# Differential attention: squares of the last head's output moved into the trailing slots

A Trainium2 kernel in raw Bass, reviewed for correctness before it was run.

## The reference

~~~python
import math
import jax, jax.numpy as jnp
from jax import lax
import numpy as np
D_MODEL = 1024
BATCH = 1
SEQ = 1024
DEPTH = 2
N_MIXERS = 2
ROPE_THETA = 500000.0
NORM_EPS = 1e-6
Q_BLOCK = 128
MLA_HEADS = 16
MLA_Q_LORA = 384
MLA_KV_LORA = 256
MLA_NOPE = 64
MLA_ROPE = 32
MLA_V = 64
MLA_QK = MLA_NOPE + MLA_ROPE
MLA_DOWN = MLA_Q_LORA + MLA_KV_LORA + MLA_ROPE
DIFF_HEADS = 8
DIFF_HEAD_DIM = 64
DIFF_V = 2 * DIFF_HEAD_DIM
DIFF_ROPE = DIFF_HEAD_DIM // 4
DIFF_QK_WIDTH = DIFF_HEADS * 2 * DIFF_HEAD_DIM
DIFF_V_WIDTH = DIFF_HEADS * DIFF_V
DIFF_QKV = 2 * DIFF_QK_WIDTH + DIFF_V_WIDTH
D_FF = 2816
CONV_WIDTH = 3
N_MLA_LAYERS = (DEPTH + N_MIXERS - 1) // N_MIXERS
N_DIFF_LAYERS = DEPTH // N_MIXERS
kernel_name = 'hybrid_mla_diffattn_convffn_encoder'
def rmsnorm(x, g=None):
    x32 = x.astype(jnp.float32)
    y = x32 * lax.rsqrt(jnp.mean(x32 * x32, axis=-1, keepdims=True) + NORM_EPS)
    if g is not None:
        y = y * g.astype(jnp.float32)
    return y.astype(x.dtype)
def rope_cos_sin(positions, rot_dim):
    inv_freq = ROPE_THETA ** (-jnp.arange(0, rot_dim, 2, dtype=jnp.float32) / rot_dim)
    ang = positions.astype(jnp.float32)[..., None] * inv_freq
    return jnp.cos(ang), jnp.sin(ang)
def apply_rope(x, cos, sin):
    extra = x.ndim - cos.ndim
    shp = cos.shape[:2] + (1,) * extra + cos.shape[-1:]
    c, s = cos.reshape(shp), sin.reshape(shp)
    half = x.shape[-1] // 2
    x32 = x.astype(jnp.float32)
    x1, x2 = x32[..., :half], x32[..., half:]
    return jnp.concatenate([x1 * c - x2 * s, x2 * c + x1 * s], axis=-1).astype(x.dtype)
def to_blocks(t):
    b, s = t.shape[:2]
    t = t.reshape((b, s // Q_BLOCK, Q_BLOCK) + t.shape[2:])
    return jnp.moveaxis(t, 1, 0)
def from_blocks(t):
    t = jnp.moveaxis(t, 0, 1)
    return t.reshape((t.shape[0], t.shape[1] * t.shape[2]) + t.shape[3:])
def mla_mixer(h, cos, sin, w_down, q_norm_g, kv_norm_g, w_uq, w_ukv, w_o):
    b, s, _ = h.shape
    down = h @ w_down
    c_q, c_kv, k_rope = jnp.split(down, [MLA_Q_LORA, MLA_Q_LORA + MLA_KV_LORA], axis=-1)
    q = (rmsnorm(c_q, q_norm_g) @ w_uq).reshape(b, s, MLA_HEADS, MLA_QK)
    q_nope = q[..., :MLA_NOPE]
    q_rope = apply_rope(q[..., MLA_NOPE:], cos, sin)
    kv = (rmsnorm(c_kv, kv_norm_g) @ w_ukv).reshape(b, s, MLA_HEADS, MLA_NOPE + MLA_V)
    k_nope, v = kv[..., :MLA_NOPE], kv[..., MLA_NOPE:]
    k_rope = apply_rope(k_rope, cos, sin)
    scale = MLA_QK ** -0.5
    def block(qb):
        qn, qr = qb
        sc = (jnp.einsum('bqhd,bkhd->bhqk', qn, k_nope)
              + jnp.einsum('bqhr,bkr->bhqk', qr, k_rope))
        p = jax.nn.softmax(sc.astype(jnp.float32) * scale, axis=-1).astype(v.dtype)
        return jnp.einsum('bhqk,bkhd->bqhd', p, v)
    o = from_blocks(lax.map(block, (to_blocks(q_nope), to_blocks(q_rope))))
    return o.reshape(b, s, MLA_HEADS * MLA_V) @ w_o
def diff_mixer(h, cos, sin, layer_idx, w_qkv, lam_q1, lam_k1, lam_q2, lam_k2, w_o):
    b, s, _ = h.shape
    q, k, v = jnp.split(h @ w_qkv, [DIFF_QK_WIDTH, 2 * DIFF_QK_WIDTH], axis=-1)
    q = q.reshape(b, s, DIFF_HEADS, 2, DIFF_HEAD_DIM)
    k = k.reshape(b, s, DIFF_HEADS, 2, DIFF_HEAD_DIM)
    v = v.reshape(b, s, DIFF_HEADS, DIFF_V)
    q = jnp.concatenate([apply_rope(q[..., :DIFF_ROPE], cos, sin), q[..., DIFF_ROPE:]], axis=-1)
    k = jnp.concatenate([apply_rope(k[..., :DIFF_ROPE], cos, sin), k[..., DIFF_ROPE:]], axis=-1)
    lam_init = 0.8 - 0.6 * math.exp(-0.3 * layer_idx)
    f32 = jnp.float32
    lam = (jnp.exp(jnp.sum(lam_q1.astype(f32) * lam_k1.astype(f32)))
           - jnp.exp(jnp.sum(lam_q2.astype(f32) * lam_k2.astype(f32))) + lam_init)
    scale = DIFF_HEAD_DIM ** -0.5
    def block(qb):
        sc = jnp.einsum('bqhcd,bkhcd->bhcqk', qb, k).astype(f32) * scale
        p = jax.nn.softmax(sc, axis=-1)
        a = (p[:, :, 0] - lam * p[:, :, 1]).astype(v.dtype)
        return jnp.einsum('bhqk,bkhe->bqhe', a, v)
    o = from_blocks(lax.map(block, to_blocks(q)))
    o = (rmsnorm(o) * (1.0 - lam_init)).astype(h.dtype)
    return o.reshape(b, s, DIFF_V_WIDTH) @ w_o
def conv_ffn(h, w_up, conv_w, conv_b, w_down):
    u = h @ w_up
    pad = CONV_WIDTH // 2
    u = lax.conv_general_dilated(
        u, conv_w[:, None, :].astype(u.dtype), window_strides=(1,), padding=((pad, pad),),
        dimension_numbers=('NWC', 'WIO', 'NWC'), feature_group_count=2 * D_FF) + conv_b
    g, val = jnp.split(u, 2, axis=-1)
    return (jax.nn.silu(g) * val) @ w_down
def setup_inputs(seed: int = 0) -> dict:
    key = jax.random.key(seed)
    ks = jax.random.split(key, 24)
    f32 = jnp.float32
    def dense(k, lead, fan_in, fan_out):
        return jax.random.normal(k, lead + (fan_in, fan_out), f32) * fan_in ** -0.5
    def gain(k, shape):
        return 1.0 + 0.02 * jax.random.normal(k, shape, f32)
    na, nb = (N_MLA_LAYERS,), (N_DIFF_LAYERS,)
    return {
        'x': jax.random.normal(ks[0], (BATCH, SEQ, D_MODEL), f32),
        'positions': jnp.broadcast_to(jnp.arange(SEQ, dtype=jnp.int32), (BATCH, SEQ)),
        'attn_norm_g': gain(ks[1], (DEPTH, D_MODEL)),
        'ffn_norm_g': gain(ks[2], (DEPTH, D_MODEL)),
        'final_norm_g': gain(ks[3], (D_MODEL,)),
        'mla_w_down': dense(ks[4], na, D_MODEL, MLA_DOWN),
        'mla_q_norm_g': gain(ks[5], na + (MLA_Q_LORA,)),
        'mla_kv_norm_g': gain(ks[6], na + (MLA_KV_LORA,)),
        'mla_w_uq': dense(ks[7], na, MLA_Q_LORA, MLA_HEADS * MLA_QK),
        'mla_w_ukv': dense(ks[8], na, MLA_KV_LORA, MLA_HEADS * (MLA_NOPE + MLA_V)),
        'mla_w_o': dense(ks[9], na, MLA_HEADS * MLA_V, D_MODEL),
        'diff_w_qkv': dense(ks[10], nb, D_MODEL, DIFF_QKV),
        'diff_lam_q1': 0.1 * jax.random.normal(ks[11], nb + (DIFF_HEAD_DIM,), f32),
        'diff_lam_k1': 0.1 * jax.random.normal(ks[12], nb + (DIFF_HEAD_DIM,), f32),
        'diff_lam_q2': 0.1 * jax.random.normal(ks[13], nb + (DIFF_HEAD_DIM,), f32),
        'diff_lam_k2': 0.1 * jax.random.normal(ks[14], nb + (DIFF_HEAD_DIM,), f32),
        'diff_w_o': dense(ks[15], nb, DIFF_V_WIDTH, D_MODEL),
        'ffn_w_up': dense(ks[16], (DEPTH,), D_MODEL, 2 * D_FF),
        'ffn_conv_w': jax.random.normal(ks[17], (DEPTH, CONV_WIDTH, 2 * D_FF), f32) * CONV_WIDTH ** -0.5,
        'ffn_conv_b': 0.02 * jax.random.normal(ks[18], (DEPTH, 2 * D_FF), f32),
        'ffn_w_down': dense(ks[19], (DEPTH,), D_FF, D_MODEL),
    }
def reference(x, positions, attn_norm_g, ffn_norm_g, final_norm_g,
              mla_w_down, mla_q_norm_g, mla_kv_norm_g, mla_w_uq, mla_w_ukv, mla_w_o,
              diff_w_qkv, diff_lam_q1, diff_lam_k1, diff_lam_q2, diff_lam_k2, diff_w_o,
              ffn_w_up, ffn_conv_w, ffn_conv_b, ffn_w_down):
    cos_a, sin_a = rope_cos_sin(positions, MLA_ROPE)
    cos_b, sin_b = rope_cos_sin(positions, DIFF_ROPE)
    for i in range(DEPTH):
        h = rmsnorm(x, attn_norm_g[i])
        j = i // N_MIXERS
        if i % N_MIXERS == 0:
            x = x + mla_mixer(h, cos_a, sin_a, mla_w_down[j], mla_q_norm_g[j], mla_kv_norm_g[j],
                              mla_w_uq[j], mla_w_ukv[j], mla_w_o[j])
        else:
            x = x + diff_mixer(h, cos_b, sin_b, i, diff_w_qkv[j], diff_lam_q1[j], diff_lam_k1[j],
                               diff_lam_q2[j], diff_lam_k2[j], diff_w_o[j])
        x = x + conv_ffn(rmsnorm(x, ffn_norm_g[i]), ffn_w_up[i], ffn_conv_w[i], ffn_conv_b[i],
                         ffn_w_down[i])
    return rmsnorm(x, final_norm_g)
_drawn_inputs = setup_inputs
def setup_inputs(seed=0):
    import zlib
    import numpy as np
    out = dict(_drawn_inputs(seed))
    spreads = {}
    factors = {'final_norm_g': 26.928,
     'mla_q_norm_g': 8.0,
     'mla_kv_norm_g': 8.0,
     'diff_lam_k2': 146.992,
     'ffn_norm_g': 8.0,
     'diff_lam_q1': 14.074,
     'diff_lam_k1': 38.126,
     'diff_lam_q2': 25.392,
     'ffn_conv_b': 8.0,
     'diff_w_qkv': 3.197,
     'diff_w_o': 3.214}
    for name, (base, spread) in spreads.items():
        noise = np.random.default_rng([zlib.crc32(name.encode()), seed]).standard_normal(out[name].shape)
        drawn = base * np.exp(spread * noise) if base else spread * noise
        out[name] = __import__('jax').numpy.asarray(drawn.astype(out[name].dtype))
    for name, factor in factors.items():
        out[name] = (out[name] * factor).astype(out[name].dtype)
    return out
~~~

## The kernel before

This version passed the check below.

Parts that the change does not touch are left out, as marked.

~~~python
import math
from contextlib import ExitStack
import numpy as np
import concourse.bass as bass
from concourse import mybir
F32 = mybir.dt.float32
F32R = mybir.dt.float32r
I32 = mybir.dt.int32
ACT = mybir.ActivationFunctionType
ALU = mybir.AluOpType
AX_X = mybir.AxisListType.X
P = 128
D_MODEL = 1024
SEQ = 1024
HALF = 512
KT = D_MODEL // P
QT = SEQ // P
NORM_EPS = 1e-6
ROPE_THETA = 500000.0
MLA_HEADS, MLA_NOPE, MLA_ROPE, MLA_V = 16, 64, 32, 64
MLA_QK = MLA_NOPE + MLA_ROPE
MLA_Q_LORA, MLA_KV_LORA = 384, 256
CQ, CKV = MLA_Q_LORA // P, MLA_KV_LORA // P
MLA_UNITS = CQ + CKV + 1
MLA_SCALE = MLA_QK ** -0.5
DIFF_HEADS, DIFF_DIM = 8, 64
DIFF_V = 2 * DIFF_DIM
DIFF_ROPE = DIFF_DIM // 4
DIFF_SCALE = DIFF_DIM ** -0.5
DIFF_LAYER = 1
LAM_INIT = 0.8 - 0.6 * math.exp(-0.3 * DIFF_LAYER)
D_FF = 2816
FT = D_FF // P
GROUPS = FT // 2
V_ATTN_G, V_FFN_G, V_FINAL_G = 0, 2 * KT, 4 * KT
V_CQ_G = 5 * KT
V_CKV_G = V_CQ_G + CQ
V_CONV_W = V_CKV_G + CKV
V_CONV_B = V_CONV_W + 2 * 3 * 2 * FT
V_COLS = V_CONV_B + 2 * 2 * FT
KB = 1024
HX_AT = 28928
HX_HI_AT, HX_LO_AT = HX_AT, HX_AT + 56 * KB
X_IN_AT = HX_LO_AT + 56 * KB
RAW_AT = X_IN_AT + 32 * KB
SUMS_AT = RAW_AT + 8 * KB
LOCAL_HI_AT = SUMS_AT + 6 * KB
LOCAL_LO_AT = LOCAL_HI_AT + 6 * KB
PARTS_AT = LOCAL_LO_AT + 6 * KB
CONV_AT = PARTS_AT + 6 * KB
WARM_AT = CONV_AT + 8 * KB
X_OUT_AT = HX_AT + 64 * KB
LATENT_KEY_AT = 69376
LATENT_AT = 155392
LATENT_FACTOR_AT = LATENT_AT + 20 * KB
VALUE_HI_AT = 179968
VALUE_LO_AT = VALUE_HI_AT + 8 * KB
LATENT_STAT_AT = VALUE_LO_AT + 8 * KB
THIRD_RAW_AT = X_IN_AT - 4 * KB
THIRD_HI_AT = WARM_AT + 512
C_IDENT, C_PAIR, C_ROPE = 0, P, 2 * P
C_COLS = C_ROPE + 4
_TWO_PI = 2.0 * math.pi
# ... lines 64 to 70 left out
PI_SAFE = 3.1415925
# ... lines 72 to 105 left out
def norm_square(act, nm, k):
    if nm.x_ready:
        nm.x_ready(act, k)
    need(act, nm.sq_added, k - len(nm.sq) + 1)
    act.activation(nm.sq[k % len(nm.sq)], nm.x(k), ACT.Square).then_inc(nm.sq_ready, 1)
def norm_root(act, nm):
    act.wait_ge(nm.mean_ready, 1)
    act.activation(nm.stat[:], nm.stat[:], ACT.Sqrt).then_inc(nm.root_ready, 1)
def norm_high(act, nm, k, half):
    i = nm.step_no(k, half)
# ... lines 116 to 126 left out
def norm_add(dve, nm, k):
    dve.wait_ge(nm.sq_ready, k + 1)
    if k == 0:
        ins = dve.tensor_copy(nm.acc, nm.sq[0])
# ... lines 131 to 162 left out
def norm_pool(pool, nm, between=None):
    for i, (k, half) in enumerate(nm.steps):
        if between and i == nm.n:
            between()
        if k % 2 == 0:
            norm_low(pool, nm, k, half, nm.lo_even)
def norm_sum(pe, nm, ones, added=None):
    pe.wait_ge(nm.sq_added, nm.n if added is None else added)
    for t in range(QT):
        mm = pe.matmul(nm.psum_sum[:, t:t + 1], nm.acc[:, t * P:(t + 1) * P], ones[:, 0:1],
                       start=(t == 0), stop=(t == QT - 1), skip_group_check=True)
    mm.then_inc(nm.sq_summed, 1)
def norm_sum_halves(pe, nm, ones, others, left):
    last = nm.sq[(nm.n - 1) % len(nm.sq)]
    parts = ((nm.acc, 1, nm.sq_added, others), (nm.acc, 0, nm.sq_added, left), (last, 1, nm.sq_ready, None))
# ... lines 178 to 194 left out
class Unscaled:
    EARLY_LOWS, EARLY_ADDS = 4, 4
# ... lines 197 to 212 left out
def unscaled_square(act, u, k):
    if k >= len(u.places):
        act.wait_ge(u.nm.sq_added, max(1, k - len(u.places)))
    act.activation(u.place(k), u.x[:, k, :], ACT.Square).then_inc(u.nm.sq_ready, 1)
def unscaled_add(eng, u, n):
    eng.wait_ge(u.nm.sq_ready, n + 1)
    if n == 1:
        ins = eng.tensor_tensor(u.total, u.place(0), u.place(1), ALU.add)
# ... lines 221 to 314 left out
EARLY_SPLITS, EARLY_PRODUCTS = 5, 2
def project_phase(nc, tag, x, hh, hl, w_dram, cst, ones, attn_dram, outputs, x_dram, spill_dram, nm, out_norm, slots,
                  ahead, acc=None, early=None):
    with ExitStack() as c:
        def sb(name, shape, dt):
            return c.enter_context(nc.sbuf_tensor(tag + name, shape, dt))
        def sem(name):
            return nc.alloc_semaphore(name=tag + name)
# ... lines 323 to 328 left out
        if acc is None:
            acc = [c.enter_context(nc.psum_tensor(f"{tag}acc{s}", [P, SEQ], F32)) for s in range(2)]
# ... lines 331 to 337 left out
        total = c.enter_context(nc.psum_tensor(tag + "total", [P, SEQ], F32))
# ... lines 339 to 342 left out
        if normed:
            scaled = [nc.alloc_sbuf_tensor_at(f"{tag}scaled{i}", [P, SEQ], F32, offset=RAW_AT + 4 * SEQ * i)
                      for i in range(3)]
            rstd = c.enter_context(nc.psum_tensor(tag + "rstd", [P, SEQ], F32))
# ... lines 347 to 369 left out
        def _(act):
# ... lines 371 to 377 left out
            def square(m):
                act.wait_ge(out_added, m + 1)
                act.activation(sq[m % 2][:], out_norm.x(m), ACT.Square).then_inc(out_norm.sq_ready, 1)
            def split(m):
                split_high(act, slots[m % 3], m // 3)
# ... lines 383 to 392 left out
            for half in range(2):
                cols = slice(half * HALF, (half + 1) * HALF)
                act.wait_ge(out_added, KT + half)
                act.activation(sq[1][:, cols], out_norm.x(KT - 1)[:, cols], ACT.Square).then_inc(out_norm.sq_ready, 1)
            norm_root(act, out_norm)
        @block.gpsimd
# ... lines 399 to 406 left out
        def _(dve):
# ... lines 408 to 427 left out
            def add_square(m, cols=slice(0, SEQ)):
                dve.wait_ge(out_norm.sq_ready, m + 1)
                dve.wait_ge(out_norm.sq_added, m + 1)
                dve.tensor_tensor(sq_acc[:, cols], sq_acc[:, cols], sq[m % 2][:, cols], ALU.add) \
# ... lines 432 to 491 left out
PAIRS = FT
HIGH_AT = {B11: 0, B21: 1, B22: 2, T3: 6, T2: 8, T1: 9, T4: 12}
LOW_AT = {B22: 3, B11: 4, B21: 5, T3: 7, T2: 10, T1: 11, T4: 13}
# ... lines 495 to 506 left out
FIRST_BLOCKS = ("S4", "S2", "S1", "A11", "A12")
PRODUCT_OF = {"A11": "P1", "A12": "P2", "S4": "P3", "A22": "P4", "S1": "P5", "S2": "P6", "S3": "P7"}
class UpBlocks:
    def __init__(self, nc, layer, spaces):
        def at(name, shape, dt, offset):
            return nc.alloc_sbuf_tensor_at(f"up{layer}_{name}", shape, dt, offset=offset)
        def sem(name):
            return nc.alloc_semaphore(name=f"up{layer}_{name}")
# ... lines 515 to 573 left out
def ffn_phase(nc, layer, x, x_out, x_dram, y_dram, up_dram, down_dram, vecs, cst, ones, nm, out_norm, unscaled, blocks, spaces,
              ahead):
    tag = f"ffn{layer}_"
    with ExitStack() as c:
        def at(name, shape, dt, offset):
            return nc.alloc_sbuf_tensor_at(tag + name, shape, dt, offset=offset)
        def sem(name):
            return nc.alloc_semaphore(name=tag + name)
# ... lines 582 to 588 left out
        ps = c.enter_context(nc.psum_tensor(tag + "ps", [P, 8 * HALF], F32))
        def bank(i):
            return ps[:, i * HALF:(i + 1) * HALF]
        BANK_A, BANK_C = (0, 2), (1, 3)
        BANK_D, BANK_F, BANK_B, BANK_E = range(4, 8)
        DOWN_BANKS = (0, 1, 6, 7, 2, 3, 4, 5)
# ... lines 595 to 597 left out
        ADDS, NACC = 2 * KT, 8
# ... lines 599 to 642 left out
        T_STEPS = [(t, q) for t in (T1, T2, T3, T4) for q in range(2)]
# ... lines 644 to 735 left out
        def _(act):
# ... lines 737 to 842 left out
            for n in range(2 * KT):
                k, cols = n // 2, slice(n % 2 * HALF, (n % 2 + 1) * HALF)
                act.wait_ge(acc_added, ADDS * (GROUPS - 1) + n + 1)
                need(act, out_norm.sq_added, n - 3)
                act.activation(sq[:, k % 2, cols], x_out[:, k, cols], ACT.Square).then_inc(out_norm.sq_ready, 1)
            norm_root(act, out_norm)
        @block.gpsimd
        def _(pool):
# ... lines 851 to 899 left out
            for n in range(2 * KT - 1):
                k, cols = n // 2, slice(n % 2 * HALF, (n % 2 + 1) * HALF)
                pool.wait_ge(out_norm.sq_ready, n + 1)
                if k == 0:
                    ins = pool.tensor_copy(sq[:, 2, cols], sq[:, 0, cols])
# ... lines 905 to 1087 left out
def mla_down_phase(nc, x, hh, hl, down_dram, x_dram, pos_dram, vecs_dram, consts_dram, table_dram, vecs, cst, ones, lat, table,
                   raw, factor, acc, nkv, value, slots, ahead):
    tag = "mdn_"
    with ExitStack() as c:
        def sb(name, shape, dt):
            return c.enter_context(nc.sbuf_tensor(tag + name, shape, dt))
        def sem(name):
            return nc.alloc_semaphore(name=tag + name)
        def psum(name, cols):
            return c.enter_context(nc.psum_tensor(tag + name, [P, cols], F32))
# ... lines 1098 to 1123 left out
        UNIT_USE = ((0, 0), (1, 0), (2, 0), (1, 1), (0, 1), (1, 2))
# ... lines 1125 to 1128 left out
        def _(sp):
# ... lines 1130 to 1140 left out
            sp.wait_ge(x_lo, KT)
            sp.wait_ge(nm.sq_ready, KT)
            sp.dma_start(r.pos, pos_dram.partition_broadcast(P)).then_inc(pos_loaded, 16)
            sp.wait_ge(slots[2].used, 1)
# ... lines 1145 to 1205 left out
        def _(pool):
# ... lines 1207 to 1211 left out
            pool.wait_ge(x_lo, KT)
            pool.wait_ge(nm.sq_ready, KT)
            rope_pool(pool, r, table, tables)
            for k in (0, 2):
# ... lines 1216 to 1221 left out
        def _(dve):
            def scale_unit(m):
                dve.wait_ge(unit_taken, m + 1)
                dve.tensor_tensor(raw[:, m, :], raw[:, m, :], factor[:], ALU.mult).then_inc(unit_scaled, 1)
            dve.memset(ones[:], 1.0).then_inc(ones_set, 1)
            for k in range(KT):
                dve.wait_ge(x_hi, k + 1)
# ... lines 1229 to 1313 left out
class ValueWeights:
    def __init__(self, nc, source):
        def sem(name):
            return nc.alloc_semaphore(name="values_" + name)
# ... lines 1318 to 1330 left out
def mla_attention_phase(nc, lat, table, q_dram, key_dram, cst, outputs, s_ps, factor, nkv, value, wq, wk, proj_ready, ahead, early):
    tag = "mat_"
    LAG_T, LAG_V = 2, 5
    HT = QT
    Q_PARTS = ({0: (0, 0, 2), 2: (0, 2, 3), 4: (1, 0, 2), 6: (1, 2, 3)}, {0: (0, 0, 3), 2: (1, 0, 3)})
    Q_SLOTS = ((2, 6), (0, 2))
    V_SLOTS, K_SLOTS, ODD_KEY_SLOT, Q_SPLIT, K_SPLIT = (0, 4), (4, 6), 1, 3, 5
    VALUE_UNITS = 2 * QT
    with ExitStack() as c:
        def sb(name, shape, dt):
            return c.enter_context(nc.sbuf_tensor(tag + name, shape, dt))
        def sem(name):
            return nc.alloc_semaphore(name=tag + name)
        def psum(name, cols):
            return c.enter_context(nc.psum_tensor(tag + name, [P, cols], F32))
# ... lines 1346 to 1412 left out
        def _(act):
# ... lines 1414 to 1441 left out
            def take_o(p):
                act.wait_ge(o_ready, p + 1)
                act.activation(o_part[0:64, :], o_ps[64:P, 0:2 * P], ACT.Copy).then_inc(o_part_done, 1)
            def head(h, parity, first, last):
                for t in range(HT):
# ... lines 1447 to 1659 left out
        def _(pe):
# ... lines 1661 to 1786 left out
            pairs(pe, head)
            for t in range(LAG_V - 1):
                slot(MLA_HEADS, 0, t, HT * MLA_HEADS + t, False, False, False)
def latent_attention(nc, space, weight_spaces, x_dram, pos_dram, vecs_dram, consts_dram, down_dram, q_dram, key_dram, value_dram, table_dram,
                     vecs, cst, ones, s_ps, ahead, early):
    def sem(name):
        return nc.alloc_semaphore(name=name)
# ... lines 1794 to 1799 left out
    with ExitStack() as c:
        def sb(name, shape, dt):
            return c.enter_context(nc.sbuf_tensor(name, shape, dt))
# ... lines 1803 to 1806 left out
        with nc.sbuf_tensor("mdn_hh", [P, KT, SEQ], F32R) as hh, nc.sbuf_tensor("mdn_hl", [P, KT, SEQ], F32R) as hl:
            raw = nc.alloc_sbuf_tensor_at("mdn_raw", [P, CQ + CKV, SEQ], F32, offset=LATENT_AT)
            factor = nc.alloc_sbuf_tensor_at("mdn_factor", [P, SEQ], F32, offset=LATENT_FACTOR_AT)
            mla_down_phase(nc, space, hh, hl, down_dram, x_dram, pos_dram, vecs_dram, consts_dram, table_dram, vecs, cst, ones, lat, table,
                           raw, factor, s_ps, nkv, value, slots, Ahead([wq[0], wk, wq[1]], [q_dram[0], key_dram[0], q_dram[1]]))
        mla_attention_phase(nc, lat, table, q_dram, key_dram, cst, space, s_ps, factor, nkv, value, wq, wk,
                            proj_ready, ahead, early)
def diff_attention_phase(nc, x, hh, hl, w_dram, table_dram, lam_dram, x_dram, attn_dram, vecs, cst, ones, nm, unscaled, pending,
                         o_norm, slots, proj_ready, ahead):
    tag = "dif_"
    LAG_V = 5
    HT = QT
    with ExitStack() as c:
        def sb(name, shape, dt):
            return c.enter_context(nc.sbuf_tensor(tag + name, shape, dt))
        def sem(name):
            return nc.alloc_semaphore(name=tag + name)
        def psum(name, cols):
            return c.enter_context(nc.psum_tensor(tag + name, [P, cols], F32))
# ... lines 1826 to 1838 left out
        p1 = [sb(f"p1{i}", [P, SEQ], F32) for i in range(2)]
        o_out = sb("o_out", [P, SEQ], F32)
        neg_max = sb("neg_max", [P, 4], F32)
        sum0, sum1 = sb("sum0", [P, 2 * HT], F32), sb("sum1", [P, 2], F32)
        inv1, ratio, eps_row = sb("inv1", [P, 2], F32), sb("ratio", [P, 2], F32), sb("eps_row", [P, HT], F32)
        through = sb("through", [P, 1], F32)
        lam, lam_prod = [plain[3][:, at:to].rearrange("p (i d) -> p i d", d=DIFF_DIM)
                         for at, to in ((0, 4 * DIFF_DIM), (4 * DIFF_DIM, 6 * DIFF_DIM))]
        lam_dot, neg_lam = sb("lam_dot", [P, 2], F32), sb("neg_lam", [P, 1], F32)
        s_ps = [psum(f"s{i}", SEQ) for i in range(2)]
        turn_ps = [psum(f"turn{i}", HALF) for i in range(2)]
        o_ps, proj_ps = psum("o", HALF), psum("proj", HALF)
        (scores_ready, max_ready, exp_done, inv_ready, ratio_ready, eps_ready, mixed) = [
            sem(n) for n in ("scores_ready", "max_ready", "exp_done", "inv_ready", "ratio_ready",
                             "eps_ready", "mixed")]
        (turned, pt_hi_done, pt_lo_done, o_ready, o_taken, o_stored, x_stored) = [
            sem(n) for n in ("turned", "pt_hi_done", "pt_lo_done", "o_ready", "o_taken", "o_stored",
                             "x_stored")]
        (proj_taken, v_hi_done, shuffled, cos_done, sine_done, rotated_ready, rot_hi, q_lo_done, k_lo_done) = [
# ... lines 1858 to 1864 left out
        nm.acc, nm.psum_sum, nm.psum_rstd = unscaled.total, s_ps[1][:, 0:QT], [s_ps[1][:]]
        first_out = (proj_ps[:], o_ps[:], s_ps[0][:, 0:HALF], s_ps[0][:, HALF:SEQ], proj_ps[:])
        def projected(h, use):
            return first_out[FIRST_BANK[use]] if isinstance(h, int) and h == 0 and use in FIRST_BANK else proj_ps[:]
        o_sq = v32
        first_v = WeightSlot(sem, "first_v", [o_out[:].rearrange("p (k m) -> p k m", m=P), v_hi[:, 0:KT, :], v_lo[:, 0:KT, :]])
        def v_tiles(use, parity):
            first = 4 if use == TURN1 else 8 * parity
            return slice(first, first + 4)
        def v_tile(k, parity):
            return k if k >= 4 else 8 * parity + k
        o_sum = o_ps[:, 2 * P:2 * P + QT]
        K0, K1, Q0, V0, V1, Q1, TURN0, TURN1 = range(8)
        SECOND = (K1, Q1, V1)
        def bank(h, use):
            if isinstance(h, int) and h == 0 and use in FIRST_BANK:
                return FIRST_BANK[use]
            if isinstance(h, int) and h == DIFF_HEADS - 1 and use in LAST_BANK:
                return 8 * h + LAST_BANK[use]
            if use in (K0, K1):
                return 8 * h + (use - 2)
            if use in (TURN0, TURN1):
                alone = isinstance(h, int) and h == DIFF_HEADS - 1
                return 8 * h + (use if alone else use + 2)
            return 8 * h + use
        FIRST_BANK = {K0: 0, Q0: 1, K1: 2, V0: 3, V1: 4}
        LAST_BANK = {Q1: 4, V1: 5}
        ROT = {K0: 0, K1: 1, Q0: 2, Q1: 3}
# ... lines 1893 to 1896 left out
        SWAP_HALVES = [i ^ (DIFF_ROPE // 2) for i in range(32)]
        def pairs(eng, head):
            head(0, 0, True, False)
            head(1, 1, False, False)
            with eng.Fori(1, DIFF_HEADS // 2 - 1) as i:
                head(2 * i, 0, False, False)
                head(2 * i + 1, 1, False, False)
            head(DIFF_HEADS - 2, 0, False, False)
            head(DIFF_HEADS - 1, 1, False, True)
        def every_slot(eng, slot):
            def head(h, parity, first, last):
                for t in range(HT):
                    slot(h, parity, t, HT * h + t, first, True, not last)
            pairs(eng, head)
            for t in range(LAG_V - 1):
                slot(DIFF_HEADS, 0, t, HT * DIFF_HEADS + t, False, False, False)
        def next_is_last(h):
            return isinstance(h, int) and h == DIFF_HEADS - 2
        block = c.enter_context(nc.Block())
        @block.sync
        def _(sp):
            def load(w, n, h, part):
                load_weight(sp, w, n, w_dram[bass.ds(3 * h + part, 1)].rearrange("a p k m -> (a p) k m"))
            def store(h):
                sp.wait_ge(o_taken, 4 * h + 4)
                sp.dma_start(attn_dram[bass.ds(h, 1)].rearrange("a p t -> (a p) t"), o_out[:]) \
                  .then_inc(o_stored, 16)
            sp.dma_start(first_v.raw, w_dram[2]).then_inc(first_v.loaded, 16)
# ... lines 1925 to 1934 left out
            load(wkv, 3, 2, 1)
            with sp.Fori(1, DIFF_HEADS - 2) as h:
                load(wkv, 2 * h + 2, h + 1, 2)
                load(wq, h + 2, h + 2, 0)
                store(h - 1)
                load(wkv, 2 * h + 3, h + 2, 1)
            last = DIFF_HEADS - 1
            load(wkv, 2 * last, last, 2)
            for h in (last - 2, last - 1):
                store(h)
            ahead.load(sp, slots)
            store(last)
            sp.wait_ge(o_stored, 16 * DIFF_HEADS)
            sp.wait_ge(x_stored, 16)
        @block.scalar
        def _(act):
# ... lines 1951 to 1966 left out
            def high_parts(h, parity, use):
# ... lines 1968 to 1976 left out
                mm.then_inc(rot_hi, 1)
            def square_head(h):
                act.wait_ge(o_taken, 4 * h)
                act.activation(o_sq[:], o_out[:], ACT.Square).then_inc(o_norm.sq_ready, 1)
            def slot(h, parity, t, n, first, scores, more):
                if t == 4 and not first:
                    square_head(h)
                if scores:
                    for m in range(2):
                        col = 2 * (t % 2) + m
                        act.wait_ge(max_ready, 2 * n + (m + 1))
                        if m == 0:
                            need(act, turned, 2 * n - 2)
                        total = sum1[:, t % 2:t % 2 + 1] if m else sum0[:, parity * HT + t:parity * HT + t + 1]
                        act.activation((p0, p1)[m][t % 2][:], s_ps[m][:], ACT.Exp,
                                       bias=neg_max[:, col:col + 1], accum_out=total).then_inc(exp_done, 1)
                        if m == 0 and t == 3:
                            take_turned_v(h, parity, TURN0)
                    if more and t == 6:
                        high_parts(h + 1, 1 - parity, Q0)
                if t % 2 == 1 and not (first and t < LAG_V):
                    p, q0 = 4 * h + (t - LAG_V) // 2, ((t - LAG_V) // 2) % 4 * 2 * P
                    act.wait_ge(o_ready, p + 1)
                    if t == LAG_V:
                        need(act, o_stored, 16 * h)
                    act.activation(o_out[:, q0:q0 + 2 * P], o_ps[:, 0:2 * P], ACT.Copy).then_inc(o_taken, 1)
                if not (first and t == 0) and (scores or t == 0):
                    m, tm = n - 1, (t - 1) % HT
                    pair = 4 * h + (t - 1) // 2
                    if first and t == 1:
                        act.wait_ge(x_stored, 16)
                    elif tm % 2 == 0:
                        need(act, o_ready, pair - 1)
                    for half in range(2):
                        act.wait_ge(turned, 2 * m + (half + 1))
                        act.activation(pt_hi[(tm // 2) % 2][:, 4 * half:4 * half + 4, (tm % 2) * P:(tm % 2 + 1) * P],
                                       turn_ps[half][:].rearrange("p (k m) -> p k m", m=P),
                                       ACT.Copy).then_inc(pt_hi_done, 1)
                if not scores:
                    return
                if t == 6 and not more:
                    ahead.split_high(act, slots)
                if t == 2 and not more:
                    take(h, V1)
                if t == 0:
                    take(h, Q1, DIFF_SCALE)
                if t == 2:
                    high_parts(h, parity, Q1)
                if t == 3:
                    take_turned_v(h, parity, TURN1)
                if more:
                    if t == 1:
                        split_high(act, wq, h + 1, bank(h, Q1) + 1)
                        take(h + 1, K0)
                    if t == 2:
                        take(h + 1, K1)
                    if t == 3:
                        high_parts(h + 1, 1 - parity, K0)
                        split_high(act, wkv, 2 * h + 2, bank(h + 1, K1) + 1)
                    if t == 4:
                        high_parts(h + 1, 1 - parity, K1)
                        take(h + 1, Q0, DIFF_SCALE)
                    if t == 5 and not next_is_last(h):
# ... lines 2040 to 2045 left out
                cols = slice(half * HALF, (half + 1) * HALF)
                act.wait_ge(unscaled.last_added, half + 1)
                act.activation(hh[:, KT - 1, cols], x[:, KT - 1, cols], ACT.Copy,
                               scale=unscaled.gain(KT - 1)).then_inc(unscaled.last_hi, 1)
            for k in range(KT - 3, KT):
                unscaled_square(act, unscaled, k)
            split_high(act, first_v, 0)
            take(0, K0)
            take(0, Q0, DIFF_SCALE)
            norm_root(act, nm)
            for half in range(2):
                cols = slice(half * HALF, (half + 1) * HALF)
                act.wait_ge(nm.spread, half + 1)
                act.activation(factor[:, cols], s_ps[1][:, cols], ACT.Copy).then_inc(factor_done, 1)
            take(0, K1)
            high_parts(0, 0, K0)
            high_parts(0, 0, Q0)
            take(0, V0)
            high_parts(0, 0, K1)
            split_high(act, wkv, 1, bank(0, K1) + 1)
            take(0, V1)
            act.wait_ge(lam_step, 2)
            act.activation(lam_dot[:], lam_dot[:], ACT.Exp).then_inc(lam_exp, 1)
            every_slot(act, slot)
            square_head(DIFF_HEADS)
            act.wait_ge(sums_taken, DIFF_HEADS)
            act.activation(o_norm.stat[:], o_norm.stat[:], ACT.Sqrt).then_inc(o_norm.root_ready, 1)
        @block.gpsimd
        def _(pool):
            def by_cosine(h, use):
                pool.wait_ge(proj_taken, bank(h, use) + 1)
                need(pool, rotated_ready, turn_no(h, use) - 1)
                half = slice(HALF, SEQ) if use in SECOND else slice(0, HALF)
                pool.tensor_tensor(by_cos[:], plain[ROT[use]][:], cosine[:, half], ALU.mult).then_inc(cos_done, 1)
            def low_q(h, use):
                pool.wait_ge(rot_hi, turn_no(h, use))
                cols = slice(HALF, SEQ) if use == Q1 else slice(0, HALF)
                for m in range(2):
                    rows = slice(64 * m, 64 * m + 64)
                    pool.tensor_tensor(q_lo[rows, cols], rotated[ROT[use]][rows, :],
                                       q_hi[rows, m, cols].bitcast(F32), ALU.subtract) \
                        .then_inc(q_lo_done, 1)
                    pool.wait_ge(q_lo_done, 4 * h + (2 * (use == Q1) + m + 1))
            def scale_v(h, use, mixes=0):
                need(pool, mixed, mixes)
                half = slice(0, HALF) if use == V0 else slice(HALF, SEQ)
                pool.wait_ge(proj_taken, bank(h, use) + 1)
                pool.tensor_tensor(v32[:, half], v32[:, half], factor[:, half], ALU.mult).then_inc(v_scaled, 1)
            def slot(h, parity, t, n, first, scores, more):
# ... lines 2095 to 2131 left out
        def _(dve):
# ... lines 2133 to 2162 left out
            def take_sums(h, parity):
# ... lines 2164 to 2167 left out
                dve.wait_ge(eps_ready, h)
                dve.wait_ge(o_norm.sq_summed, h)
                dve.scalar_tensor_tensor(o_norm.stat[:, bass.ds(QT * h - QT, QT)], o_sum, 1.0 / o_norm.width,
                                         eps_row[:], ALU.mult, ALU.add).then_inc(sums_taken, 1)
            def slot(h, parity, t, n, first, scores, more):
                if t == LAG_V and not first and not more:
                    take_sums(h, 1 - parity)
                turn = not (first and t == 0) and (scores or t == 0)
# ... lines 2176 to 2239 left out
            dve.wait_ge(lam_step, 1)
            dve.tensor_reduce(lam_dot[:], lam_prod, AX_X, ALU.add).then_inc(lam_step, 1)
            def by_cosine_here(use):
                half = slice(HALF, SEQ) if use in SECOND else slice(0, HALF)
# ... lines 2244 to 2263 left out
            dve.wait_ge(lam_exp, 1)
            dve.scalar_tensor_tensor(neg_lam[:], lam_dot[:, 1:2], -LAM_INIT, lam_dot[:, 0:1], ALU.add,
                                     ALU.subtract).then_inc(lam_step, 1)
            dve.wait_ge(lam_step, 3)
            every_slot(dve, slot)
            take_sums(DIFF_HEADS, 1)
            norm_rstd(dve, o_norm)
        @block.tensor
        def _(pe):
# ... lines 2273 to 2276 left out
                beginning = isinstance(h, int) and h == 0 and use in FIRST_BANK
                if not beginning:
                    need(pe, proj_taken, bank(h, use))
                elif use == V1:
                    pe.wait_ge(proj_taken, bank(0, K0) + 1)
                for k in range(KT):
                    if beginning and use in (K0, K1) and k >= unscaled.EARLY_LOWS:
                        pe.wait_ge(unscaled.late_lo, (KT - unscaled.EARLY_LOWS) * half + (k - unscaled.EARLY_LOWS) + 1)
                    if between and k == between_at:
                        between()
                    mm = three_passes(pe, projected(h, use), w.hi[:, k, :], w.lo[:, k, :], hh[:, k, cols],
                                      hl[:, k, cols], k == 0, k == KT - 1)
                mm.then_inc(proj_ready, 1)
            def turn_v(h, use):
                pe.wait_ge(proj_taken, bank(h, use))
                pe.wait_ge(v_scaled, 2 * h + (1 if use == TURN0 else 2))
                for k in range(4):
                    k0 = (4 * (use - TURN0) + k) * P
                    mm = pe.transpose(proj_ps[:, k * P:(k + 1) * P], v32[:, k0:k0 + P],
                                      cst[:, C_IDENT:C_IDENT + P])
                mm.then_inc(proj_ready, 1)
            def sum_head(h):
                pe.wait_ge(o_norm.sq_ready, h)
                for t in range(QT):
                    mm = pe.matmul(o_sum[:, t:t + 1], o_sq[:, t * P:(t + 1) * P], ones[:, 0:1],
                                   start=(t == 0), stop=(t == QT - 1), skip_group_check=True)
                mm.then_inc(o_norm.sq_summed, 1)
            def values(h, parity, t):
                p, b = 4 * h + (t - LAG_V) // 2, ((t - LAG_V) // 2) % 2
                pe.wait_ge(pt_lo_done, 4 * p + 4)
                if t == LAG_V:
                    need(pe, sums_taken, h)
                    pe.wait_ge(proj_taken, bank(h, TURN1) + 1)
                need(pe, o_taken, p)
                for k in range(QT):
                    tile = v_tile(k, parity if t >= LAG_V else 1 - parity)
                    mm = three_passes(pe, o_ps[:, 0:2 * P], v_hi[:, tile, :], v_lo[:, tile, :],
                                      pt_hi[b][:, k, :], pt_lo[b][:, k, :], k == 0, k == QT - 1)
                mm.then_inc(o_ready, 1)
            def slot(h, parity, t, n, first, scores, more):
                if scores:
                    if first and t == 0:
                        pe.wait_ge(proj_taken, bank(0, V0) + 1)
                    if t == 0:
                        pe.wait_ge(k_lo_done, 2 * h + 2)
                        pe.wait_ge(q_lo_done, 4 * h + 2)
                    if t == 4:
                        pe.wait_ge(q_lo_done, 4 * h + 4)
                    queries = slice(t * P, (t + 1) * P)
# ... lines 2326 to 2340 left out
                if t == 5 and scores and not more:
                    sum_head(h)
                if t % 2 == 1 and not (first and t < LAG_V):
                    values(h, parity, t)
                if not (first and t == 0) and (scores or t == 0):
# ... lines 2346 to 2370 left out
            project(0, K0, wkv, 0)
            project(0, Q0, wq, 0, lambda: norm_sum(pe, nm, ones, KT - 1), KT - 2)
            project(0, K1, wkv, 0, lambda: norm_spread(pe, nm, cst[:, C_IDENT:C_IDENT + P]), 1)
            project(0, V0, first_v, 0)
            project(0, V1, first_v, 0)
            every_slot(pe, slot)
            sum_head(DIFF_HEADS)
def final_norm_phase(nc, x, out_dram, vecs, cst, nm):
    tag = "fin_"
    with ExitStack() as c:
        staging = nc.alloc_sbuf_tensor_at(tag + "staging", [P, KT, SEQ], F32, offset=X_IN_AT)
        rstd, rstd_again = [c.enter_context(nc.psum_tensor(tag + n, [P, SEQ], F32)) for n in ("rstd", "rstd_again")]
        stored, spread_again, gained, copied, pool_scaled = [
            nc.alloc_semaphore(name=tag + n) for n in ("stored", "spread_again", "gained", "copied", "pool_scaled")]
# ... lines 2385 to 2432 left out
def encoder_trunk(nc, x, pos, vecs_in, consts_in, mla_down, mla_q, mla_keys, mla_values, mla_o, up0, down0, diff_qkv,
                  lam, diff_o, up1, down1, out):
    diff_dram = nc.dram_tensor("diff_outputs", (KT, P, SEQ), F32, kind="Internal").ap()
    x_spill = nc.dram_tensor("x_spill", (P, KT, SEQ), F32, kind="Internal").ap()
    y_dram = nc.dram_tensor("ffn_products", (FT, P, SEQ), F32, kind="Internal").ap()
    table_dram = nc.dram_tensor("rope_tables", (2, P, SEQ), F32, kind="Internal").ap()
    with ExitStack() as c:
        def sb(name, shape, dt):
            return c.enter_context(nc.sbuf_tensor(name, shape, dt))
        vecs, cst, ones = sb("vecs", [P, V_COLS], F32), sb("cst", [P, C_COLS], F32), sb("ones", [P, 1], F32)
        spaces = [weight_space(sb, f"weights{i}") for i in range(2)]
        def slots(tag, totals, used=None, counts=(lambda n: n, lambda n: n)):
            return [WeightSlot(lambda n: nc.alloc_semaphore(name=n), f"{tag}_w{i}", spaces[i], used, counts[i],
# ... lines 2446 to 2448 left out
        outer_banks = [heads_scope.enter_context(nc.psum_tensor(f"outer{i}", [P, SEQ], F32)) for i in range(2)]
        early = [nc.alloc_sbuf_tensor_at("early_" + n, [P, KT, SEQ], F32R, offset=at)
                 for n, at in (("hh", HX_AT), ("hl", HX_AT + 32 * KB))]
        heads_space = heads_scope.enter_context(nc.sbuf_tensor("heads", [P, KT, SEQ], F32, side="right"))
        with nc.cleanup_on_exit():
            latent_attention(nc, heads_space, spaces, x, pos, vecs_in, consts_in, mla_down, mla_q, mla_keys, mla_values, table_dram,
                             vecs, cst, ones, outer_banks,
                             Ahead(mo, (mla_o[0], mla_o[1])), early)
        def norm(name, width=D_MODEL, per_tile=False):
            stat = sb(name + "_stat", [P, QT * KT if per_tile else QT], F32)
            return Norm(lambda n: nc.alloc_semaphore(name=n), name, KT, width, stat, per_tile)
# ... lines 2460 to 2464 left out
        qkv_done = nc.alloc_semaphore(name="diff_proj_ready")
        qkv = slots("qkv", (2 * DIFF_HEADS - 1, DIFF_HEADS), qkv_done, [lambda n: 8 * DIFF_HEADS - 2] * 2)
        sb("align", [P, 32], F32)
        hh, hl = sb("hh", [P, KT, SEQ], F32R), sb("hl", [P, KT, SEQ], F32R)
# ... lines 2469 to 2471 left out
        with nc.cleanup_on_exit():
            project_phase(nc, "mo_", xs, hh, hl, mla_o, cst, ones, None, heads_space, x, x_spill, None, ffn0_norm,
                          mo, UpAhead(up_blocks[0], up0), outer_banks, early)
        heads_scope.close()
        with nc.sbuf_tensor("x_first", [P, KT, SEQ], F32) as x_first:
            unscaled = Unscaled(diff_norm, lambda n: nc.alloc_semaphore(name=n), x_first, hh, hl,
                                lambda k: vecs[:, V_ATTN_G + KT * DIFF_LAYER + k:V_ATTN_G + KT * DIFF_LAYER + k + 1])
            with nc.cleanup_on_exit():
                pending = ffn_phase(nc, 0, xs, x_first, x_spill, y_dram, up0, down0, vecs, cst, ones, ffn0_norm, diff_norm,
                                    unscaled, up_blocks[0], spaces, Ahead(qkv, (diff_qkv[1], diff_qkv[0])))
        with nc.cleanup_on_exit():
            diff_attention_phase(nc, x_first, hh, hl, diff_qkv, table_dram, lam, x_spill, diff_dram, vecs, cst, ones,
                                 diff_norm, unscaled, pending, head_norm, qkv, qkv_done, Ahead(do, (diff_o[0], diff_o[1])))
        xs = x_in(1)
        with nc.cleanup_on_exit():
            project_phase(nc, "do_", xs, hh, hl, diff_o, cst, ones, diff_dram, None, x_spill, x_spill, head_norm,
                          ffn1_norm, do, UpAhead(up_blocks[1], up1))
        x_second = sb("x_second", [P, KT, SEQ], F32)
        with nc.cleanup_on_exit():
            ffn_phase(nc, 1, xs, x_second, x_spill, y_dram, up1, down1, vecs, cst, ones, ffn1_norm, final_norm,
                      None, up_blocks[1], spaces, None)
        final_norm_phase(nc, x_second, out, vecs, cst, final_norm)
# ... lines 2494 to 2539 left out
def pack_diff(w):
    t = pack_tiles(w).reshape(3, DIFF_HEADS, P, KT, P)
    return np.ascontiguousarray(t.transpose(1, 0, 2, 3, 4)).reshape(3 * DIFF_HEADS, P, KT, P)
def kernel(**inputs):
# ... lines 2544 to 2561 left out
    for name, a in laid_out.items():
        arrays["in_" + name] = np.ascontiguousarray(a)
        args.append(nc.dram_tensor("in_" + name, a.shape, mybir.dt.from_np(a.dtype), kind="ExternalInput").ap())
    out = nc.dram_tensor("out", (P, KT, SEQ), F32, kind="ExternalOutput").ap()
# ... lines 2566 to 2569 left out
~~~

## The change

The change shortens the tail after the last head of the differential attention. The single square of the whole head output, formerly issued after every slot, is split in two. The first three quarters are squared from `o_out` while the last value product is still being computed, and the last quarter is squared straight from `o_ps` before its copy. The tensor engine begins the head's sum of squares on the early part and waits for the rest at column tile 6, and a dummy Sqrt loads the activation table ahead of the final root.

~~~diff
--- before.py
+++ after.py
@@ -1998,8 +1998,10 @@
                     p, q0 = 4 * h + (t - LAG_V) // 2, ((t - LAG_V) // 2) % 4 * 2 * P
                     act.wait_ge(o_ready, p + 1)
                     if t == LAG_V:
                         need(act, o_stored, 16 * h)
+                    if not scores and t == LAG_V - 2:
+                        act.activation(o_sq[:, q0:q0 + 2 * P], o_ps[:, 0:2 * P], ACT.Square).then_inc(o_norm.sq_ready, 1)
                     act.activation(o_out[:, q0:q0 + 2 * P], o_ps[:, 0:2 * P], ACT.Copy).then_inc(o_taken, 1)
                 if not (first and t == 0) and (scores or t == 0):
                     m, tm = n - 1, (t - 1) % HT
                     pair = 4 * h + (t - 1) // 2
@@ -2011,8 +2013,12 @@
                         act.wait_ge(turned, 2 * m + (half + 1))
                         act.activation(pt_hi[(tm // 2) % 2][:, 4 * half:4 * half + 4, (tm % 2) * P:(tm % 2 + 1) * P],
                                        turn_ps[half][:].rearrange("p (k m) -> p k m", m=P),
                                        ACT.Copy).then_inc(pt_hi_done, 1)
+                if not scores and t == LAG_V - 4:
+                    act.activation(lam_dot[:, 0:1], ones[:, 0:1], ACT.Sqrt)
+                    act.wait_ge(o_taken, 4 * h - 1)
+                    act.activation(o_sq[:, 0:3 * HALF // 2], o_out[:, 0:3 * HALF // 2], ACT.Square).then_inc(o_norm.sq_ready, 1)
                 if not scores:
                     return
                 if t == 6 and not more:
                     ahead.split_high(act, slots)
@@ -2066,9 +2072,8 @@
             take(0, V1)
             act.wait_ge(lam_step, 2)
             act.activation(lam_dot[:], lam_dot[:], ACT.Exp).then_inc(lam_exp, 1)
             every_slot(act, slot)
-            square_head(DIFF_HEADS)
             act.wait_ge(sums_taken, DIFF_HEADS)
             act.activation(o_norm.stat[:], o_norm.stat[:], ACT.Sqrt).then_inc(o_norm.root_ready, 1)
         @block.gpsimd
         def _(pool):
@@ -2297,8 +2302,10 @@
                 mm.then_inc(proj_ready, 1)
             def sum_head(h):
                 pe.wait_ge(o_norm.sq_ready, h)
                 for t in range(QT):
+                    if isinstance(h, int) and h == DIFF_HEADS and t == 6:
+                        pe.wait_ge(o_norm.sq_ready, h + 1)
                     mm = pe.matmul(o_sum[:, t:t + 1], o_sq[:, t * P:(t + 1) * P], ones[:, 0:1],
                                    start=(t == 0), stop=(t == QT - 1), skip_group_check=True)
                 mm.then_inc(o_norm.sq_summed, 1)
             def values(h, parity, t):
~~~

## The check

The check is the build for the chip, then a run in the instruction-level simulator with its race detector on. The run must end, and the outputs must be finite and agree with the reference within bounds. The ways it can end:

A. it passes
B. a data race: two accesses to the same memory (SBUF, PSUM or DRAM) that nothing orders, a PSUM bank conflict among them
C. a semaphore race: a wait that different increments can meet, or an increment or clear that is not ordered with a wait and can change what the wait sees
D. deadlock or hang: instructions wait on each other for ever, whether the build finds the cycle, the simulator stops, or the run times out
E. NaN or inf turns up in an output or on the way
F. wrong values: finite, but they differ from the reference by more than the check allows
G. a read of memory that was never written or still holds another tile's data, or an access out of bounds
H. the build refuses the kernel: no space, an operand or instruction that the hardware rules do not allow, or a check of the builder such as low-precision accumulation
I. the chip stops the program with an error

## The review, before the run

**Trip trace.** With `LAG_V = 5` the trailing slots are h = 8, t = 0..3, with `scores` false.
- At t = 1, p = 30 and q0 = 512. The copy fills `o_out[:, 512:768]` and `o_taken` becomes 31.
- The new `act.wait_ge(o_taken, 4 * h - 1)` waits for 31, so the square of `0:3 * HALF // 2` (0:768) sees p = 28, 29 and 30 complete.
- At t = 3, p = 31 and q0 = 768. The new Square fills `o_sq[:, 768:1024]` from `o_ps`, then the copy makes `o_taken` 32.

**Counts.** `square_head` runs for h = 1..7, so `sq_ready` is 7 before the tail. The new squares make it 8 and 9. `sum_head(8)` waits for 8, then for 9 at t = 6, and column 6 * 128 = 768 is exactly where the late part starts. All increments come from the scalar engine in order. The counts are safe, with no deadlock.

**`o_sq` (an alias of `v32`).** Its previous reader is `sum_head(7)`. The tensor engine issues `values` for p = 30 after that, and the scalar engine waits for `o_ready` 31 before the early square. The late square writes columns that matmuls 0..5 do not read. Safe.

**`lam_dot`.** The vector engine's read for `neg_lam` finishes before `dve.wait_ge(lam_step, 3)`. Every later `max_ready` that the scalar engine waited for follows it, so the dummy Sqrt overwrites a dead value. Its input `ones` is initialised and the result is unused. Safe.

**`o_out`.** `store(last)` still waits for `o_taken` 32. Safe.

**`o_ps`: the doubtful place.** `o_ps` is `psum("o", HALF)`: 512 fp32 per partition, 2 KiB, one bank. `o_sum = o_ps[:, 2 * P:2 * P + QT]` lies in that bank beside the value result `o_ps[:, 0:2 * P]`. Both cover all 128 partitions, so disjoint columns give no protection. The Trainium skill's page "PSUM — Partial Sum Buffer" says two engines must not access one bank and quadrant at the same time, even at different columns.

Before the change, `square_head(8)` waited for `o_taken` 32 before raising `sq_ready` to 8. `sum_head(8)` could therefore start only after the last scalar read of `o_ps`. That wait was also the bank guard.

Now `sq_ready` reaches 8 at trailing t = 1, before p = 31 is taken. The tensor engine then proceeds as follows:
1. `values(8, 0, 3)` finishes and raises `o_ready` to 32.
2. `sum_head(8)` passes `pe.wait_ge(o_norm.sq_ready, h)`, which is already met.
3. Matmuls t = 0..5 write `o_sum[:, 0:6]`.

The same `o_ready` 32 releases the scalar engine's new Square, which reads `o_ps[:, 0:2 * P]`. Nothing orders that read with those six matmul writes. Both start from the same event, so they overlap in practice too.

The wait for `sq_ready` 9 covers only the Square. The `ACT.Copy` of `o_ps` into `o_out` follows it and signals `o_taken`, which `sum_head` never waits for. Matmuls 6 and 7 are therefore unordered with the Copy. The vector engine's `take_sums(DIFF_HEADS, 1)` waits only for `sums_taken`, `eps_ready` and `sq_summed`, so it may read this bank during the Copy as well.

Earlier heads avoid this. `square_head(h)` waits for `o_taken` 4h, and `values` has `need(pe, sums_taken, h)` and `need(pe, o_taken, p)`. The kernel serialises `o_ps` by bank everywhere else shown. The omitted tail of the tensor engine's `slot` would need an `o_taken` 32 wait to close the gap, and nothing visible suggests one.

**Numerics and shapes.** Squaring the fp32 PSUM value equals squaring its fp32 copy. The slices are both 256 wide. The `start` flag at t = 0 clears written-bits, not the finished p = 31 data. Values would be right if the accesses were ordered.

The least trust belongs to `sum_head(8)` running against the scalar reads of `o_ps` at trailing t = 3.

A 8%, B 84%, C 2%, D 1%, E 1%, F 1%, G 1%, H 1%, I 1%.
Forecast: B.

## The result

The version failed with a data race.

~~~text
PsumBankConflict: PSUM bank conflict (core 0): Activation READ(dif_o) and the earlier PE WRITE(dif_o) both use PSUM bank 6, partitions 0-31, and nothing orders them: the earlier instruction is PE instruction #10040 and engine Activation is only synchronized with PE instructions through #10034. Two engines may not access one 2048-byte PSUM bank within the same 32-partition quadrant at the same time, reads included and whether or not their bytes overlap (here partitions 0-127 on PE and 0-127 on Activation): the bank is one single-ported RAM per partition and the hardware does not arbitrate. On trn2 the NEFF runs to completion and NRT reports TRAINIUM_NC_ERROR_TYPE_PSUM_COLLISION (NRT_EXEC_COMPLETED_WITH_ERR, code 1004), a colliding read can return corrupted data and a colliding Activation or DVE write is mostly dropped; measured for every pairing of a PE write, an Activation read or write and a DVE read or write in one block, clean across quadrants and across banks. Order the two with a semaphore wait, or put them on different banks. (neuron-cc's scheduler fences such pairs, in a pass concourse does not run; Tile serializes the accesses to each PSUM bank.)
Prior Instruction I-13969 :  PE Matmult out=[dt.float32@dif_o_set+261:[[512, 128], [1, 1]]] in=[dt.float32@ones_set:[[1, 128], [1, 1]], dt.float32@dif_v32_set+640:[[1024, 128], [1, 128]]] start_tensor_calc=False stop_tensor_calc=False tile_size=(128, 128) tile_position=(0, 0) 
Current Instruction I-9414 : ACT Activation wait:S[dif_o_ready]>=32 out=[dt.float32@dif_v32_set+768:[[1024, 128], [1, 256]]] in=[dt.float32@dif_o_set:[[512, 128], [1, 256]], 0, 1, 0] func=ActivationFunctionType.Square  update:S[head_norm_sq_ready]++1
~~~

## The repair

A later version passed the same check. Against the failing version:

~~~diff
--- before.py
+++ after.py
@@ -1867,19 +1867,20 @@
         def projected(h, use):
             return first_out[FIRST_BANK[use]] if isinstance(h, int) and h == 0 and use in FIRST_BANK else proj_ps[:]
         o_sq = v32
         first_v = WeightSlot(sem, "first_v", [o_out[:].rearrange("p (k m) -> p k m", m=P), v_hi[:, 0:KT, :], v_lo[:, 0:KT, :]])
         def v_tiles(use, parity):
             first = 4 if use == TURN1 else 8 * parity
             return slice(first, first + 4)
         def v_tile(k, parity):
             return k if k >= 4 else 8 * parity + k
-        o_sum = o_ps[:, 2 * P:2 * P + QT]
+        def o_sum(h):
+            return proj_ps[:, 0:QT] if isinstance(h, int) and h == DIFF_HEADS else o_ps[:, 2 * P:2 * P + QT]
         K0, K1, Q0, V0, V1, Q1, TURN0, TURN1 = range(8)
         SECOND = (K1, Q1, V1)
         def bank(h, use):
             if isinstance(h, int) and h == 0 and use in FIRST_BANK:
                 return FIRST_BANK[use]
             if isinstance(h, int) and h == DIFF_HEADS - 1 and use in LAST_BANK:
                 return 8 * h + LAST_BANK[use]
             if use in (K0, K1):
                 return 8 * h + (use - 2)
@@ -2166,19 +2167,19 @@
                 dve.tensor_tensor(v_lo[:, tiles, :], proj_ps[:].rearrange("p (k m) -> p k m", m=P),
                                   v_hi[:, tiles, :].bitcast(F32), ALU.subtract).then_inc(proj_taken, 1)
             def take_sums(h, parity):
                 cols = slice(HT * parity, HT * parity + HT)
                 need(dve, sums_taken, h - 1)
                 dve.scalar_tensor_tensor(eps_row[:], sum0[:, cols], NORM_EPS, sum0[:, cols], ALU.mult,
                                          ALU.mult).then_inc(eps_ready, 1)
                 dve.wait_ge(eps_ready, h)
                 dve.wait_ge(o_norm.sq_summed, h)
-                dve.scalar_tensor_tensor(o_norm.stat[:, bass.ds(QT * h - QT, QT)], o_sum, 1.0 / o_norm.width,
+                dve.scalar_tensor_tensor(o_norm.stat[:, bass.ds(QT * h - QT, QT)], o_sum(h), 1.0 / o_norm.width,
                                          eps_row[:], ALU.mult, ALU.add).then_inc(sums_taken, 1)
             def slot(h, parity, t, n, first, scores, more):
                 if t == LAG_V and not first and not more:
                     take_sums(h, 1 - parity)
                 turn = not (first and t == 0) and (scores or t == 0)
                 tm = (t - 1) % HT
                 if scores:
                     for m in range(2):
                         col = 2 * (t % 2) + m
@@ -2299,19 +2300,19 @@
                     k0 = (4 * (use - TURN0) + k) * P
                     mm = pe.transpose(proj_ps[:, k * P:(k + 1) * P], v32[:, k0:k0 + P],
                                       cst[:, C_IDENT:C_IDENT + P])
                 mm.then_inc(proj_ready, 1)
             def sum_head(h):
                 pe.wait_ge(o_norm.sq_ready, h)
                 for t in range(QT):
                     if isinstance(h, int) and h == DIFF_HEADS and t == 6:
                         pe.wait_ge(o_norm.sq_ready, h + 1)
-                    mm = pe.matmul(o_sum[:, t:t + 1], o_sq[:, t * P:(t + 1) * P], ones[:, 0:1],
+                    mm = pe.matmul(o_sum(h)[:, t:t + 1], o_sq[:, t * P:(t + 1) * P], ones[:, 0:1],
                                    start=(t == 0), stop=(t == QT - 1), skip_group_check=True)
                 mm.then_inc(o_norm.sq_summed, 1)
             def values(h, parity, t):
                 p, b = 4 * h + (t - LAG_V) // 2, ((t - LAG_V) // 2) % 2
                 pe.wait_ge(pt_lo_done, 4 * p + 4)
                 if t == LAG_V:
                     need(pe, sums_taken, h)
                     pe.wait_ge(proj_taken, bank(h, TURN1) + 1)
                 need(pe, o_taken, p)
~~~

## Why

**The fault.** The value result and the sums of squares share one PSUM tensor. `o_ps` is `psum("o", HALF)`, which is 512 fp32 per partition and therefore one 2 KiB bank. `o_sum = o_ps[:, 2 * P:2 * P + QT]` starts at column 256 of that bank. Counting `s_ps` as four banks and `turn_ps` as two puts `o_ps` in bank 6, as the message says.

Before the change, `square_head(DIFF_HEADS)` held `act.wait_ge(o_taken, 4 * h)` with h = 8. `sq_ready` could reach 8 only after the copy for p = 31, the last scalar read of `o_ps`. `sum_head(8)` waits for `sq_ready` 8, so that wait also kept the tensor engine off the bank until the scalar engine had left it.

The change raises `sq_ready` to 8 earlier, in the trailing slot t = `LAG_V - 4` = 1, after `o_taken` 31. The order then is:

1. In trailing slot t = 3, `values` works on p = 32 + (3 - 5) // 2 = 31, and its last matmul raises `o_ready` to 32.
2. The tensor engine goes on to `sum_head(8)`. Its wait for 8 does not depend on the copy for p = 31 and can already be met, so matmuls t = 0..5 write `o_sum`.
3. The scalar engine, released by `o_ready` 32, runs the new Square, which reads `o_ps[:, 0:2 * P]`.

Nothing orders steps 2 and 3.

**The message fits by count.** The matmul writes `dif_o_set+261` = 256 + 5 and reads `dif_v32_set+640` = 5 * 128, so it is t = 5. The Square writes `dif_v32_set+768`, which is q0 = 3 * 256, and waits for `dif_o_ready` at 32. The scalar engine is synchronised "through #10034" and the offender is "#10040". The gap of six equals the six matmuls t = 0..5 if each is one instruction and the wait before them is not counted.

**The repair.** `o_sum` becomes a function. For the integer h = `DIFF_HEADS` it returns `proj_ps[:, 0:QT]`, another bank, and for every other h it returns the old slice. The matmul in `sum_head` and the read in `take_sums` both use it, so writer and reader move together. All changed lines serve this one move. For earlier heads they change nothing.

This is a cure. The tensor engine no longer writes bank 6 while the scalar engine reads it, so no order is needed. The new bank is free by then: `values(7, ...)` at t = `LAG_V` waits for `proj_taken` at `bank(7, TURN1) + 1` = 64. That count comes after the vector engine's last subtraction from `proj_ps`, which itself uses the finished `v_hi`. The vector engine's read of the new sums is ordered by `dve.wait_ge(o_norm.sq_summed, h)`.

The split squares, the wait at t = 6 and the dummy Sqrt stay in the passing version, so none of them was a fault in itself.

**Another way.** A `pe.wait_ge(o_taken, 4 * DIFF_HEADS)` before `sum_head(DIFF_HEADS)` should also order the pair. It would put the sum back behind the copy and give up the early start of the sum. Not run.

**Not settled.** The tool names only one pair. By the code as printed, two more were unordered: the matmuls of `sum_head(8)`, 6 and 7 included, against the `ACT.Copy`, which follows the Square that raises `sq_ready` to 9, and the vector engine's read of `o_sum` against the same copy. No message confirms either. The repair removes both along with the first.

## On a chip

Yes, it could do harm. The Trainium skill's PSUM page reports that a TensorE write and a ScalarE read on one bank and quadrant raise `PSUM_COLLISION` even at disjoint columns, that the run ends with status 1004 and that the reader mostly gets wrong data, so the last quarter of head 7's squares could be corrupted. Both sides are released by the same matmul, so overlap is likely by the code, but nothing shown ran this version on a chip.

## The review in hindsight

The forecast was right in letter, place and mechanism. The deciding step was to ask what the deleted wait had protected besides its data: "That wait was also the bank guard." The review had set the columns of `o_sum` and of the value result side by side in one bank. It found that `o_ready` 32 releases the Square while `sq_ready` 8 is already met, and named matmuls t = 0..5. The message names t = 5 and that Square.

The two further pairs it listed, matmuls 6 and 7 and the vector read against the copy, follow from the code but were not reported by the tool. Its remark about an `o_taken` 32 wait concerned what the omitted code might already hold, not a repair. The later version closed the gap by moving the last sum to the bank of `proj_ps`, which keeps the overlap.

## What to carry to other kernels

When a change lets an engine start earlier by splitting or moving a semaphore increment, list everything the old increment ordered, not just the data it announced. For PSUM, check by bank and 32-partition quadrant: disjoint columns of one bank still conflict, and reads count too, even a read by one engine against a read by another. If the overlap is wanted, give the two engines different banks, and check that the new bank's last readers and writers on other engines are behind a wait that the new writer has already passed.
